# Moving the last two value-row transposes of the prompt attention phase to other PSUM banks, and reordering the vector engine's early modulation work in the query projection

A Trainium2 kernel in raw Bass, reviewed for correctness before it was run.

## The reference

~~~python
import math
import jax, jax.numpy as jnp
from jax import lax
import numpy as np
D_MODEL = 2048
BATCH = 1
SEQ = 512
DEPTH = 1
DEC_BATCH = 8
DEC_SEQ = 8
PAST_LEN = 256
PAGE_SIZE = 128
D_ATT = D_MODEL // 2
HD_A = 64
H_A = D_ATT // (2 * HD_A)
H_M = 4
D_MV = D_MODEL // 2
DV_M = D_MV // H_M
DK_M = DV_M // 2
D_MQK = H_M * DK_M
CHUNK = 64
QBLK = 128
EPS = 1e-6
SPLITS = (D_ATT, D_ATT, D_ATT, D_ATT, D_MQK, D_MQK, D_MV, D_MV, D_MV, H_M, H_M, D_MODEL, D_MODEL)
D_IN = 4 * D_ATT + 2 * D_MQK + 3 * D_MV + 2 * H_M + 2 * D_MODEL
kernel_name = 'hybrid_diffattn_mlstm_step'
def rmsnorm(x, g):
    xf = x.astype(jnp.float32)
    xf = xf * lax.rsqrt(jnp.mean(xf * xf, axis=-1, keepdims=True) + EPS)
    return (xf * g.astype(jnp.float32)).astype(x.dtype)
def split_in(u):
    idx = [int(i) for i in np.cumsum(SPLITS)[:-1]]
    return jnp.split(u, idx, axis=-1)
def alibi_slopes():
    return 2.0 ** (-8.0 * jnp.arange(1, H_A + 1, dtype=jnp.float32) / H_A)
def diff_attention(q, k, v, q_pos, k_pos, lam):
    s = jnp.einsum('bqhcd,bkhcd->bhcqk', q.astype(jnp.float32), k.astype(jnp.float32)) * (HD_A ** -0.5)
    dist = (q_pos[:, None] - k_pos[None, :]).astype(jnp.float32)
    bias = -alibi_slopes()[:, None, None, None] * dist[None, None]
    s = jnp.where(k_pos[None, :] <= q_pos[:, None], s + bias, -jnp.inf)
    p = jax.nn.softmax(s, axis=-1)
    a = p[:, :, 0] - lam * p[:, :, 1]
    return jnp.einsum('bhqk,bkhe->bqhe', a.astype(v.dtype), v)
def mlstm_chunk(carry, xs):
    C, n, m = carry
    q, k, v, ig, lf = xs
    L = q.shape[2]
    b = jnp.cumsum(lf, axis=-1)
    a = b + m[..., None]
    causal = jnp.tril(jnp.ones((L, L), dtype=bool))
    dmat = jnp.where(causal, b[..., :, None] - b[..., None, :] + ig[..., None, :], -jnp.inf)
    m_t = jnp.maximum(a, jnp.max(dmat, axis=-1))
    s = jnp.einsum('bhtk,bhsk->bhts', q, k) * jnp.exp(dmat - m_t[..., None])
    inter = jnp.exp(a - m_t)
    num = inter[..., None] * jnp.einsum('bhtk,bhvk->bhtv', q, C) + jnp.einsum('bhts,bhsv->bhtv', s, v)
    den = inter * jnp.einsum('bhtk,bhk->bht', q, n) + jnp.sum(s, axis=-1)
    h = num / jnp.maximum(jnp.abs(den), jnp.exp(-m_t))[..., None]
    m_new = m_t[..., -1]
    wk = jnp.exp(b[..., -1:] - b + ig - m_new[..., None])
    decay = jnp.exp(a[..., -1] - m_new)
    C_new = decay[..., None, None] * C + jnp.einsum('bhs,bhsv,bhsk->bhvk', wk, v, k)
    n_new = decay[..., None] * n + jnp.einsum('bhs,bhsk->bhk', wk, k)
    return (C_new, n_new, m_new), h
def mlstm(q, k, v, ig, lf, C0, n0, m0):
    B, T = q.shape[:2]
    L = math.gcd(T, CHUNK)
    nc = T // L
    def to_chunks(x):
        x = jnp.moveaxis(x.astype(jnp.float32), 2, 1)
        x = x.reshape(x.shape[:2] + (nc, L) + x.shape[3:])
        return jnp.moveaxis(x, 2, 0)
    xs = (to_chunks(q), to_chunks(k), to_chunks(v), to_chunks(ig), to_chunks(lf))
    carry0 = (C0.astype(jnp.float32), n0.astype(jnp.float32), m0.astype(jnp.float32))
    (C1, n1, m1), h = lax.scan(mlstm_chunk, carry0, xs)
    h = jnp.moveaxis(h, 0, 2).reshape(B, H_M, T, DV_M)
    return jnp.transpose(h, (0, 2, 1, 3)).astype(q.dtype), C1, n1, m1
def attend_prompt(q, k_rows, v_rows, lam):
    B, T = q.shape[:2]
    nb = T // QBLK
    k = k_rows.reshape(B, T, H_A, 2, HD_A)
    pos = jnp.arange(T, dtype=jnp.int32)
    qb = jnp.moveaxis(q.reshape(B, nb, QBLK, H_A, 2, HD_A), 1, 0)
    pb = pos.reshape(nb, QBLK)
    out = lax.map(lambda args: diff_attention(args[0], k, v_rows, args[1], pos, lam), (qb, pb))
    return jnp.moveaxis(out, 0, 1).reshape(B, T, H_A, 2 * HD_A)
def attend_sample(q, k_rows, v_rows, lam, cache_k, cache_v, page_table):
    Bd, T = q.shape[:2]
    past_len = page_table.shape[1] * PAGE_SIZE
    k_past = cache_k[page_table].reshape(Bd, past_len, H_A, 2 * HD_A)
    v_past = cache_v[page_table].reshape(Bd, past_len, H_A, 2 * HD_A)
    k_all = jnp.concatenate([k_past.astype(k_rows.dtype), k_rows], axis=1).reshape(Bd, past_len + T, H_A, 2, HD_A)
    v_all = jnp.concatenate([v_past.astype(v_rows.dtype), v_rows], axis=1)
    q_pos = past_len + jnp.arange(T, dtype=jnp.int32)
    k_pos = jnp.arange(past_len + T, dtype=jnp.int32)
    return diff_attention(q, k_all, v_all, q_pos, k_pos, lam)
def sublayer(x, c, attend, C0, n0, m0, lam, lam_init, w_ada, b_ada, norm_pre, norm_post, w_in,
             b_igate, b_fgate, attn_head_norm, mlstm_head_norm, w_br_a, w_br_m, w_out):
    B, T, _ = x.shape
    mod = jax.nn.silu(c) @ w_ada + b_ada
    shift, scale, gate = jnp.split(mod[:, None, :], 3, axis=-1)
    h = rmsnorm(x, norm_pre) * (1 + scale) + shift
    u = h @ w_in
    q_a, k_a, v_a, z_a, q_m, k_m, v_m, o_m, z_m, i_m, f_m, g_a, g_m = split_in(u)
    q_a = q_a.reshape(B, T, H_A, 2, HD_A)
    k_rows = k_a.reshape(B, T, H_A, 2 * HD_A)
    v_rows = v_a.reshape(B, T, H_A, 2 * HD_A)
    att = attend(q_a, k_rows, v_rows, lam)
    att = rmsnorm(att, attn_head_norm.reshape(H_A, 2 * HD_A)) * (1 - lam_init)
    y_a = (att.reshape(B, T, D_ATT) * jax.nn.silu(z_a)) @ w_br_a
    qm = q_m.reshape(B, T, H_M, DK_M)
    km = k_m.reshape(B, T, H_M, DK_M) * (DK_M ** -0.5)
    vm = v_m.reshape(B, T, H_M, DV_M)
    ig = (i_m + b_igate).astype(jnp.float32)
    lf = jax.nn.log_sigmoid((f_m + b_fgate).astype(jnp.float32))
    hm, C1, n1, m1 = mlstm(qm, km, vm, ig, lf, C0, n0, m0)
    hm = rmsnorm(hm, mlstm_head_norm.reshape(H_M, DV_M)).reshape(B, T, D_MV)
    y_m = (jax.nn.sigmoid(o_m) * hm * jax.nn.silu(z_m)) @ w_br_m
    y = (jax.nn.sigmoid(g_a) * y_a + jax.nn.sigmoid(g_m) * y_m) @ w_out
    out = x + gate * rmsnorm(y, norm_post)
    return out, k_rows, v_rows, C1, n1, m1
def setup_inputs(seed: int = 0) -> dict:
    key = jax.random.key(seed)
    ks = jax.random.split(key, 28)
    n_pages = PAST_LEN // PAGE_SIZE
    n_used = DEC_BATCH * n_pages
    n_pool = n_used + max(1, n_used // 4)
    page_table = jax.random.permutation(ks[0], n_pool)[:n_used].astype(jnp.int32).reshape(DEC_BATCH, n_pages)
    nrm = jax.random.normal
    f32 = jnp.float32
    return {
        'x_prompt': nrm(ks[1], (BATCH, SEQ, D_MODEL), f32),
        'x_sample': nrm(ks[2], (DEC_BATCH, DEC_SEQ, D_MODEL), f32),
        'cache_k': nrm(ks[3], (DEPTH, n_pool, PAGE_SIZE, H_A, 2 * HD_A), f32),
        'cache_v': nrm(ks[4], (DEPTH, n_pool, PAGE_SIZE, H_A, 2 * HD_A), f32),
        'state_C': 0.1 * nrm(ks[5], (DEPTH, DEC_BATCH, H_M, DV_M, DK_M), f32),
        'state_n': 0.5 * nrm(ks[6], (DEPTH, DEC_BATCH, H_M, DK_M), f32),
        'state_m': nrm(ks[7], (DEPTH, DEC_BATCH, H_M), f32),
        'page_table': page_table,
        'c_prompt': nrm(ks[8], (BATCH, D_MODEL), f32),
        'c_sample': nrm(ks[9], (DEC_BATCH, D_MODEL), f32),
        'w_ada': 0.5 * D_MODEL ** -0.5 * nrm(ks[10], (DEPTH, D_MODEL, 3 * D_MODEL), f32),
        'b_ada': 0.02 * nrm(ks[11], (DEPTH, 3 * D_MODEL), f32),
        'norm_pre': 1.0 + 0.05 * nrm(ks[12], (DEPTH, D_MODEL), f32),
        'norm_post': 1.0 + 0.05 * nrm(ks[13], (DEPTH, D_MODEL), f32),
        'w_in': D_MODEL ** -0.5 * nrm(ks[14], (DEPTH, D_MODEL, D_IN), f32),
        'b_igate': 0.1 * nrm(ks[15], (DEPTH, H_M), f32),
        'b_fgate': jnp.linspace(3.0, 6.0, H_M, dtype=f32) + 0.1 * nrm(ks[16], (DEPTH, H_M), f32),
        'lambda_q1': 0.1 * nrm(ks[17], (DEPTH, HD_A), f32),
        'lambda_k1': 0.1 * nrm(ks[18], (DEPTH, HD_A), f32),
        'lambda_q2': 0.1 * nrm(ks[19], (DEPTH, HD_A), f32),
        'lambda_k2': 0.1 * nrm(ks[20], (DEPTH, HD_A), f32),
        'attn_head_norm': 1.0 + 0.05 * nrm(ks[21], (DEPTH, D_ATT), f32),
        'mlstm_head_norm': 1.0 + 0.05 * nrm(ks[22], (DEPTH, D_MV), f32),
        'w_br_a': D_ATT ** -0.5 * nrm(ks[23], (DEPTH, D_ATT, D_MODEL), f32),
        'w_br_m': D_MV ** -0.5 * nrm(ks[24], (DEPTH, D_MV, D_MODEL), f32),
        'w_out': D_MODEL ** -0.5 * nrm(ks[25], (DEPTH, D_MODEL, D_MODEL), f32),
    }
def reference(x_prompt, x_sample, cache_k, cache_v, state_C, state_n, state_m, page_table, c_prompt, c_sample,
              w_ada, b_ada, norm_pre, norm_post, w_in, b_igate, b_fgate, lambda_q1, lambda_k1, lambda_q2,
              lambda_k2, attn_head_norm, mlstm_head_norm, w_br_a, w_br_m, w_out):
    xp, xs = x_prompt, x_sample
    kp_l, vp_l, Cp_l, np_l, mp_l = [], [], [], [], []
    ks_l, vs_l, Cs_l, ns_l, ms_l = [], [], [], [], []
    for layer in range(DEPTH):
        lam_init = 0.8 - 0.6 * math.exp(-0.3 * layer)
        lam = (jnp.exp(jnp.dot(lambda_q1[layer], lambda_k1[layer]).astype(jnp.float32))
               - jnp.exp(jnp.dot(lambda_q2[layer], lambda_k2[layer]).astype(jnp.float32)) + lam_init)
        weights = (w_ada[layer], b_ada[layer], norm_pre[layer], norm_post[layer], w_in[layer], b_igate[layer],
                   b_fgate[layer], attn_head_norm[layer], mlstm_head_norm[layer], w_br_a[layer], w_br_m[layer],
                   w_out[layer])
        B = xp.shape[0]
        C0 = jnp.zeros((B, H_M, DV_M, DK_M), jnp.float32)
        n0 = jnp.zeros((B, H_M, DK_M), jnp.float32)
        m0 = jnp.zeros((B, H_M), jnp.float32)
        xp, kp, vp, Cp, n_p, mp = sublayer(xp, c_prompt, attend_prompt, C0, n0, m0, lam, lam_init, *weights)
        ck, cv = cache_k[layer], cache_v[layer]
        att_s = lambda q, k, v, lm: attend_sample(q, k, v, lm, ck, cv, page_table)
        xs, k_s, v_s, Cs, n_s, ms = sublayer(xs, c_sample, att_s, state_C[layer], state_n[layer], state_m[layer],
                                             lam, lam_init, *weights)
        kp_l.append(kp); vp_l.append(vp); Cp_l.append(Cp); np_l.append(n_p); mp_l.append(mp)
        ks_l.append(k_s); vs_l.append(v_s); Cs_l.append(Cs); ns_l.append(n_s); ms_l.append(ms)
    return (xp, xs,
            jnp.stack(kp_l), jnp.stack(vp_l), jnp.stack(Cp_l), jnp.stack(np_l), jnp.stack(mp_l),
            jnp.stack(ks_l), jnp.stack(vs_l), jnp.stack(Cs_l), jnp.stack(ns_l), jnp.stack(ms_l))
_drawn_inputs = setup_inputs
def setup_inputs(seed=0):
    import zlib
    import numpy as np
    out = dict(_drawn_inputs(seed))
    spreads = {}
    factors = {'norm_post': 3.851,
     'b_igate': 8.0,
     'lambda_q1': 4.645,
     'lambda_k1': 8.0,
     'lambda_q2': 8.0,
     'lambda_k2': 8.0,
     'attn_head_norm': 4.725,
     'mlstm_head_norm': 6.974}
    for name, (base, spread) in spreads.items():
        noise = np.random.default_rng([zlib.crc32(name.encode()), seed]).standard_normal(out[name].shape)
        drawn = base * np.exp(spread * noise) if base else spread * noise
        out[name] = __import__('jax').numpy.asarray(drawn.astype(out[name].dtype))
    for name, factor in factors.items():
        out[name] = (out[name] * factor).astype(out[name].dtype)
    return out
~~~

## The kernel before

This version passed the check below.

Parts that the change does not touch are left out, as marked.

~~~python
import math
from contextlib import ExitStack
import concourse.bass as bass
from concourse import mybir
F32 = mybir.dt.float32
F32R = mybir.dt.float32r
I32 = mybir.dt.int32
ALU = mybir.AluOpType
ACT = mybir.ActivationFunctionType
AX = mybir.AxisListType
P = 128
D = 2048
KT = D // P
TP = 512
NB = 8
TS = 8
NS = NB * TS
T = TP + NS
HALF = T // 2
GSPLIT = 256
KG = KT // 2
V0 = 4 * KG - 4
QN = 4 * KG
NT = TP // P
HA = 8
DH = 64
HM = 4
DV = 256
DATT = HA * P
DMV = HM * DV
DMQK = HM * P
PAGES = 2
EPS = 1e-6
LAM_INIT = 0.8 - 0.6 * math.exp(-0.3 * 0)
NEG = -1e30
LOW = -3e38
SLOPE = [2.0 ** (-8.0 * (h + 1) / HA) for h in range(HA)]
COL_QA = 0
COL_KA = DATT
COL_VA = 2 * DATT
COL_ZA = 3 * DATT
COL_QM = 4 * DATT
COL_KM = COL_QM + DMQK
COL_VM = COL_KM + DMQK
COL_OM = COL_VM + DMV
COL_ZM = COL_OM + DMV
COL_IF = COL_ZM + DMV
COL_GA = COL_IF + 2 * HM
COL_GM = COL_GA + D
CW = 256
NG = KT // 2
LOOKAHEAD = 3
LAST_ORDER = (0, 4, 1, 2, 3)
RING = 4
A0 = 11 * NG + 5
STEPS = HA * NT
AW = 512
AQ = 4
ADA_CHUNKS = 8
ADA_SLOTS = 4
ADA_N = ADA_CHUNKS * AQ
GATE_CHUNKS = 4
GATE_LOADS = {NG * (5 + i) + at: (ADA_CHUNKS + 1 + i) * AQ + r for i in range(GATE_CHUNKS - 1) for r, at in enumerate((5, 6, 8, 10))}
GATE_LOADS.update({NG * 4 + 7: ADA_N + 2, NG * 5: ADA_N + 3})
PH_PAIRS = [(COL_QA, 4), (COL_KA, 4), (COL_VA, 4), (COL_QM, 4), (COL_VM, 4), (COL_ZA, 4), (COL_OM, 4), (COL_ZM, 4)]
PAIRS1 = 32
S_F = PAIRS1 * NG
QW = 4 * P
BR_BLOCKS = (4, 4, 0, 0)
BR_BEFORE = (0, 6, 12, 14)
FQ = 4
FGRAN = 3 * KT
S_G = S_F + FQ * FGRAN
S_END = S_G + FQ * KT
MATS = [(i, kind, S_F + FGRAN * i + first, n) for i in range(FQ) for kind, first, n in
# ... lines 76 to 96 left out
def build(nc, x_prompt, x_sample, cache_k, cache_v, state_C, state_n, state_m, page_table, c_prompt, c_sample,
# ... lines 98 to 104 left out
    row_scratch = nc.dram_tensor("row_scratch", [2, HM, TP], F32, kind="Internal").ap()
    y_scratch = nc.dram_tensor("y_scratch", [KT, P, T], F32, kind="Internal").ap()
    ctx = ExitStack()
    with ctx:
# ... lines 109 to 124 left out
        def ps(name, shape):
            return ctx.enter_context(nc.psum_tensor(name, shape, F32))
        def sem(name):
            return ctx.enter_context(nc.semaphore(name))
# ... lines 129 to 206 left out
        V_PRE, V_POST, V_ADA, V_HA, V_HM = 0, 16, 32, 80, 88
# ... lines 208 to 365 left out
        def _(sp):
# ... lines 367 to 379 left out
            def gate_load(n):
                i, r = n // AQ - ADA_CHUNKS, n % AQ
                sp.wait_ge(ada_used, n - ADA_SLOTS + 1)
                if n == ADA_N + 2:
                    for cb in range(2):
                        sp.wait_ge(bank_free[cb], V0 + 4)
                col = 2 * D + i * AW
                for half in range(2):
# ... lines 388 to 459 left out
            for nth, tt in enumerate(LAST_ORDER):
                dst = y_prompt[0, tt * P:(tt + 1) * P, :] if tt < NT else y_sample.rearrange("b t d -> (b t) d")
                for half in range(2):
                    sp.wait_ge(fin_done, 2 * nth + half + 1)
                    cols = slice(half * D // 2, (half + 1) * D // 2)
                    sp.dma_start(dst[:, cols], y_tok[0:dst.shape[0], tt, cols]).then_inc(stores, 16)
            sp.wait_ge(stores, 32 * (NT + 1))
        @nc_block.tensor
        def _(pe):
            def mm(out, lhsT, rhs, start=True, stop=True):
                return nc.tensor.matmul(out, lhsT, rhs, start=start, stop=stop, skip_group_check=True)
            def granule(slot, hi, lo, kt, first, last, free, second=None, rows=None):
                done = None
                for cb in range(2):
                    if cb and rows is not None:
                        ada_rows(mod_rows, rows, AQ)
                    if first and free is not None:
                        pe.wait_ge(bank_free[cb], free)
                    for t in range(2):
                        if t and not cb and second is not None:
                            pe.wait_ge(*second)
                        wh = w_hi[:, slot, t, cb * P:(cb + 1) * P]
                        wl = w_lo[:, slot, t, cb * P:(cb + 1) * P]
                        for n, (w, h) in enumerate(((wh, hi), (wh, lo), (wl, hi))):
                            for a in range(2):
                                done = mm(gemm[:, cb, a, 0:HALF], w, h[:, kt + t, a * HALF:(a + 1) * HALF],
                                          start=first and t == 0 and n == 0, stop=last and t == 1 and n == 2)
                    if last and cb == 0:
                        done.then_inc(block0_done, 1)
                done.then_inc(gemm_used, 1)
            def to_tokens(src, ready, free, dst=None):
                pe.wait_ge(*ready)
                pe.wait_ge(*free)
                for j in range(NT):
                    nc.tensor.transpose(bank_s[:, 0, j * P:(j + 1) * P], src[:, j * P:(j + 1) * P], ident[:])
                nc.tensor.transpose(bank_s[0:NS, 1, 0:P], src[:, TP:T], ident[:]).then_inc(dst, 1)
            def ada_round(n):
                c, r = n // AQ, n % AQ
                if r == 0 and c:
                    pe.wait_ge(row_out, c)
                pe.wait_ge(ada_ready[n % ADA_SLOTS], 32 * (n // ADA_SLOTS + 1))
                for t in range(AQ):
                    done = mm(bank_a[32 * t:32 * t + 32, 0:AW], c_pad[:, AQ * r + t, :], ada_slot(n)[:, t, :],
                              start=r == 0, stop=r == AQ - 1)
                done.then_inc(ada_used, 1)
            def ada_rows(rows, n, blocks):
                pe.wait_ge(row_out, n + 1)
                if not isinstance(n, int) or n:
                    pe.wait_ge(mod_done, n)
                for b in range(blocks):
                    done = nc.tensor.transpose(bank_o[:, b * P:(b + 1) * P], rows[:, b * P:(b + 1) * P], ident[:])
                done.then_inc(row_tp, 1)
            pe.wait_ge(const_ready, 1)
            pe.wait_ge(in_c, 32)
            for kt in range(KT):
                done = nc.tensor.transpose(bank_a[:, kt * 9:(kt + 1) * 9], c_rows[:, kt * P:(kt + 1) * P], ident[0:9, 0:9])
            done.then_inc(ct_ready, 1)
            def x_to_features(tt):
                pe.wait_ge(x_normed, tt + 1)
                n = P if tt < NT else NS
# ... lines 520 to 570 left out
            pe.wait_ge(in_vec, 16 * 5)
            nc.tensor.transpose(bank_o[:, 0:96], vec_in[:], ident[0:96, 0:96]).then_inc(ct_ready, 1)
            x_to_features(1)
            x_to_features(2)
# ... lines 575 to 597 left out
            for g in range(NG):
# ... lines 599 to 603 left out
                if g == 4:
                    pe.wait_ge(mod_done, ADA_CHUNKS + GATE_CHUNKS)
                    pe.wait_ge(gate_vec, 4)
                    pe.wait_ge(tok_done, 8)
                    pe.wait_ge(const_ready, 3)
                    for i in range(NT):
                        mm(bank_o[0:HM, i * P:TP], lf[:, i, :], tri[:, 0:TP - i * P], start=i == 0, stop=i == NT - 1)
                    mm(bank_a[0:HM, 0:NS], lf[0:NS, NT, :], tri_bd[:])
                    for i in range(NT):
                        nc.tensor.transpose(bank_s[0:HM, 1, i * P:(i + 1) * P], gt[:, i, 0:HM], ident[:])
                    nc.tensor.transpose(bank_a[0:HM, NS:2 * NS], gt[0:NS, NT, 0:HM], ident[0:NS, 0:NS]).then_inc(rows_ps, 1)
            with pe.Fori(9, 11) as p:
                for g in range(NG):
# ... lines 617 to 621 left out
            def scores(s):
                h, qb = s // NT, s % NT
                n = (qb + 1) * P
                if s:
                    pe.wait_ge(sc_max, s)
                for c in range(2):
                    done = mm(bank_s[:, c, 0:n], q_att[c * DH:(c + 1) * DH, h, qb * P:n], k_att[c * DH:(c + 1) * DH, h, 0:n])
                done.then_inc(sc_ps, 1)
            def weights_t(s):
                qb = s % NT
                pe.wait_ge(a_ready, s + 1)
                if s:
                    pe.wait_ge(at_sb, s)
                for kb in range(qb + 1):
                    done = nc.tensor.transpose(bank_a[:, kb * P:(kb + 1) * P], e_map[:, s % 2, 0, kb * P:(kb + 1) * P], ident[:])
                done.then_inc(at_ps, 1)
            def values(s):
                h, qb = s // NT, s % NT
                pe.wait_ge(at_sb, s + 1)
                if s:
                    pe.wait_ge(pv_sb, s)
                for kb in range(qb + 1):
                    done = mm(bank_o[:, 0:P], v_att[:, kb, h * P:(h + 1) * P], a_t[:, kb * P:(kb + 1) * P],
                              start=kb == 0, stop=kb == qb)
                done.then_inc(pv_ps, 1)
            for x in range(11 * NG, 16 * NG):
                p, g = x // NG, x % NG
                in_granule(p, g)
                if 0 <= x - A0 - 2 < STEPS:
                    weights_t(x - A0 - 2)
                if 0 <= x - A0 - 3 < STEPS:
                    values(x - A0 - 3)
                if p in (11, 12) and g < 2:
                    if p == 12:
                        pe.wait_ge(sc_max, x - A0)
                    to_tokens(stage[:, g, :], (bank_free[g], V0 + p), (tok_done, 2 * (p - 5) + g), tok_ps)
                    if p == 12:
                        pe.wait_ge(tok_done, 2 * (p - 5) + g + 1)
                if x == A0:
                    pe.wait_ge(k_kept, HA)
                if x == 11 * NG + 4:
                    pe.wait_ge(rows_exp, 1)
                    pe.wait_ge(tok_done, 14)
                    for i in range(NT + 1):
                        n = P if i < NT else NS
                        nc.tensor.transpose(bank_s[0:n, 1, 4 * i:4 * i + 4], row_g[:, i * P:i * P + n], ident[0:HM, 0:HM])
                        nc.tensor.transpose(bank_s[0:n, 1, 32 + 4 * i:36 + 4 * i], row_y[:, i * P:i * P + n], ident[0:HM, 0:HM])
                    nc.tensor.transpose(bank_s[0:NB, 1, 64:68], row_s[:, 3 * NS:3 * NS + NB], ident[0:HM, 0:HM]).then_inc(rows_tok_ps, 1)
                    pe.wait_ge(rows_tok, 1)
                if 0 <= x - A0 < STEPS:
                    scores(x - A0)
            def keys_t(b, half):
                pe.wait_ge(in_k, 32 * (b + 1))
                if b or half:
                    pe.wait_ge(kt_sb, 2 * b + half)
                if not half and b:
                    pe.wait_ge(an_r, 2 * b - 1)
                if not b and not half:
                    pe.wait_ge(sc_max, STEPS)
                for j in range(4):
                    for pg in range(PAGES):
                        h = 4 * half + j
# ... lines 684 to 686 left out
            def scores_s(b):
# ... lines 688 to 692 left out
                else:
                    pe.wait_ge(at_sb, STEPS)
                for hh in range(2):
                    for j in range(4):
# ... lines 697 to 705 left out
            def weights_s(b):
# ... lines 707 to 710 left out
                else:
                    pe.wait_ge(pv_sb, STEPS)
                for kb in range(PAGES):
                    nc.tensor.transpose(bank_o[:, kb * P:(kb + 1) * P], e_smp[:, kb * P:(kb + 1) * P], ident[:])
                nc.tensor.transpose(bank_o[0:NS, 2 * P:3 * P], e_smp[:, 2 * P:2 * P + NS], ident[:]).then_inc(as_ps, 1)
            def values_s(b):
                pe.wait_ge(as_sb, b + 1)
# ... lines 718 to 762 left out
            for x in range(16 * NG, 24 * NG):
# ... lines 764 to 780 left out
                if c < 32:
# ... lines 782 to 786 left out
                    if c % 4 == 3:
                        pe.wait_ge(kt_sb, 2 * b + 2)
                        if p >= 17:
                            pe.wait_ge(tok_done, 17 + 2 * (p - 17) + g // 4)
                        norm_sum(b, bank_s[:, 0, :])
                if d >= 0:
# ... lines 793 to 808 left out
                    if 2 <= q < 6:
                        if q == 3:
                            if hd:
                                pe.wait_ge(mst_sb, hd)
                            else:
                                pe.wait_ge(tok_done, 24)
                                pe.wait_ge(pvs_sb, NB)
                        if q > 2:
# ... lines 817 to 821 left out
            def smp_bcast(hd):
# ... lines 823 to 825 left out
                pe.wait_ge(in_n0, 16)
                nc.tensor.transpose(bank_o[:, 192:192 + NB], n0[:, hd, :], ident[0:NB, 0:NB]).then_inc(sb_ps, 1)
            def smp_states_t(hd, lot):
                pe.wait_ge(in_c0[lot], 64 * (hd + 1))
# ... lines 830 to 909 left out
            def wide_granule(m, slot, of, first, last):
                hi, lo, both = of
                for b in range(4):
                    if first:
                        pe.wait_ge(bank_free[b // 2], V0 + 32 + (2 * m - 1 + b % 2 if m else 0))
                    wh, wl = (w[:, b * P:(b + 1) * P] for w in wide(slot))
                    for n, (w, h) in enumerate(((wh, hi), (wh, lo), (wl, hi))):
# ... lines 917 to 950 left out
            def out_quad(q, kts):
                m = 4 * FQ + q
                for kt in range(kts):
# ... lines 954 to 959 left out
                    for tt in range(NT):
                        if first:
                            pe.wait_ge(bank_free[tt // 2], V0 + 32 + 2 * m - 1 + tt % 2)
                        rows = slice(tt * P, (tt + 1) * P)
                        for n, (h, w) in enumerate(((hi, wh), (lo, wh), (hi, wl))):
# ... lines 965 to 992 left out
        def _(act):
# ... lines 994 to 1003 left out
            def block_ready(p, cb):
                act.wait_ge(*((block0_done, V0 + p + 1) if cb == 0 else (gemm_used, NG * (p + 1))))
            def inv_root(dst, src, scale, signal, nth, bias=None):
                go(dst, src, ACT.Ln, scale=scale, bias=eps[:, 0:1] if bias is None else bias).then_inc(signal, 1)
                act.wait_ge(signal, 2 * nth + 1)
                go(dst, dst, ACT.Exp, scale=-0.5).then_inc(signal, 1)
            act.dma_start(c_rows[0:1, :], c_prompt).then_inc(in_c, 16)
            act.dma_start(c_rows[1:9, :], c_sample).then_inc(in_c, 16)
            for dst, src in ((V_PRE, norm_pre), (V_POST, norm_post), (V_ADA, b_ada), (V_HA, attn_head_norm), (V_HM, mlstm_head_norm)):
                n = src.shape[1] // P
                act.dma_start(vec_in[dst:dst + n, :], src[0].rearrange("(n p) -> n p", p=P)).then_inc(in_vec, 16)
            act.wait_ge(pad_ready, 1)
            act.dma_start(w_pad[:, :, 0:8], w_in2[:, COL_IF:COL_IF + 8].rearrange("(k p) c -> p k c", p=P)).then_inc(in_wif, 16)
# ... lines 1017 to 1042 left out
            for n in range(QN):
# ... lines 1044 to 1046 left out
                if c == 0:
                    for cb in range(2):
                        act.wait_ge(*((block0_done, n + 1) if cb == 0 else (gemm_used, n + 1)))
                        go(halves(q_acc[2 * v + cb][:]), block(cb), scale=DH ** -0.5).then_inc(bank_free[cb], 1)
                split_hi((n + LOOKAHEAD) % RING, (n + LOOKAHEAD) // RING, n + LOOKAHEAD)
            def to_stage(dst, p, cb, n, scale=1.0):
                block_ready(p, cb)
                act.wait_ge(tok_ps, n)
                go(halves(dst[:, cb, :]), block(cb), scale=scale).then_inc(bank_free[cb], 1)
            for g in range(NG):
                ahead(4, g)
# ... lines 1058 to 1065 left out
            for cb in range(2):
                block_ready(4, cb)
                go(halves(stage[:, cb, :]), block(cb)).then_inc(bank_free[cb], 1)
            with act.Fori(5, 8) as p:
                for g in range(NG):
# ... lines 1071 to 1080 left out
            for x in range(11 * NG, 16 * NG):
# ... lines 1082 to 1090 left out
                if 0 <= s < STEPS:
                    n = (s % NT + 1) * P
                    act.wait_ge(at_ps, s + 1)
                    if s:
                        act.wait_ge(pv_ps, s)
                    go(a_t[:, 0:n], bank_a[:, 0:n]).then_inc(at_sb, 1)
                s = x - A0 - 4
                if 0 <= s < STEPS:
                    act.wait_ge(pv_ps, s + 1)
                    go(att[:, s // NT, s % NT * P:(s % NT + 1) * P], bank_o[:, 0:P]).then_inc(pv_sb, 1)
                s = x - A0 - 1
                if 0 <= s < STEPS:
                    n = (s % NT + 1) * P
                    act.wait_ge(sc_max, s + 1)
                    for c in range(2):
                        done = go(e_map[:, s % 2, c, 0:n], e_map[:, s % 2, c, 0:n], ACT.Exp, bias=nmx[:, s % 2, c:c + 1],
                                  accum_out=rsum[:, s % 2, c:c + 1])
                    done.then_inc(sc_exp, 1)
                if g == NG - 1:
                    for cb in range(2):
                        block_ready(p, cb)
                        if p == 11:
                            act.wait_ge(tok_ps, 13 + cb)
                            dst, scale = stage[:, cb, :], 1.0
                        elif p < 14:
                            dst, scale = q_mls[:, 2 * (p - 12) + cb, :], 1.0
                        else:
                            dst, scale = k_mls[:, 2 * (p - 14) + cb, :], P ** -0.5
                        go(halves(dst), block(cb), scale=scale).then_inc(bank_free[cb], 1)
            for x in range(16 * NG, 24 * NG):
                p, g = x // NG, x % NG
                c, d = x - 16 * NG, x - 20 * NG
                ahead(p, g)
                if x == 16 * NG:
                    act.wait_ge(pv_ps, STEPS)
                    go(att[:, HA - 1, TP - P:TP], bank_o[:, 0:P]).then_inc(pv_sb, 1)
                b = c // 4
                if c < 32 and c % 4 in (1, 2):
# ... lines 1129 to 1145 left out
                if c < 32 and c % 4 == 3:
# ... lines 1147 to 1150 left out
                    else:
                        act.wait_ge(pv_sb, STEPS)
                    go(sq_att[:], att[:, b, 0:TP], ACT.Square).then_inc(an_sq, 1)
                if d == 4:
# ... lines 1155 to 1177 left out
                if g == NG - 1:
# ... lines 1179 to 1182 left out
                    for cb in range(2):
                        block_ready(p, cb)
                        if p < 20:
                            act.wait_ge(tok_ps, 16 + 2 * (p - 16) + cb - 1)
                            if p == 16:
                                act.wait_ge(sc_max, STEPS)
                            go(halves(v_stage[:, cb, :]), block(cb)).then_inc(bank_free[cb], 1)
                        else:
                            if p > 20:
# ... lines 1192 to 1198 left out
            for x in range(24 * NG, 28 * NG):
# ... lines 1200 to 1229 left out
                if g == NG - 1:
                    for cb in range(2):
                        block_ready(p, cb)
                        act.wait_ge(z_used, 2 * (p - 20) + cb - 1)
                        go(halves(z_act[:, cb, :]), block(cb), ACT.Tanh, scale=0.5).then_inc(bank_free[cb], 1)
            act.wait_ge(sss_ps, HM)
            inv_root(d_s[:], bank_a[:, 384:384 + NS], 1.0 / DV, sr_ready, HM - 1)
# ... lines 1237 to 1280 left out
            def square(m, q, tt, before):
                act.wait_ge(block0_done, V0 + 32 + 4 * m + tt + 1)
                if before:
                    act.wait_ge(yq_done, before)
                go(y_junk[:], gemm[:, tt // 2, tt % 2, :], ACT.Square, accum_out=y_ssq[:, tt, q:q + 1]).then_inc(yq_done, 1)
            act.wait_ge(c_outs[0], 64 * HM)
            for x in range(S_F, S_END):
# ... lines 1288 to 1312 left out
                elif kt == n - 1:
                    for b in range(4):
                        if kind in ("ga", "gm"):
                            if kind == "ga" and b == 0 and i:
                                act.wait_ge(y_stored, 64 * i)
                            act.wait_ge(block0_done, V0 + 32 + 4 * m + b + 1)
                            go((g_a if kind == "ga" else g_m)[:, b, 0:TP], gemm[:, b // 2, b % 2, :], ACT.Tanh, scale=0.5).then_inc(bank_free[b // 2], 1)
                        if kind == "out":
                            square(m, i, b, 5 * i + b)
                    copy_s(m, x)
        @nc_block.vector
        def _(dve):
            V = nc.vector
# ... lines 1326 to 1343 left out
            def norm_x(tt):
# ... lines 1345 to 1348 left out
                V.tensor_scalar(x_tile[tt][0:n, :], x_tile[tt][0:n, :], rinv[0:n, tt:tt + 1], None, ALU.mult)\
                 .then_inc(x_normed, 1)
            def row_copy(dst, src, p):
                dve.wait_ge(ada_used, AQ * (p + 1))
                V.tensor_copy(dst, src).then_inc(row_out, 1)
            def quarters(b, blocks):
                return bank_o[:, b * P:(b + blocks) * P].rearrange("p (b t x) -> p b x t", t=AQ, x=32)[:, :, 0:9, :]
# ... lines 1356 to 1367 left out
            def ss_rows(c):
                row_copy(mod_rows[:], bank_a[:, 0:AW], c)
            def ss_out(c):
                dve.wait_ge(row_tp, c + 1)
                for part in range(2):
# ... lines 1373 to 1384 left out
            def q_sum(c, v, n, cb):
                dve.wait_ge(*((block0_done, 4 * c + v + 1) if cb == 0 else (gemm_used, n + 1)))
                acc = q_acc[2 * v + cb]
                dst = acc[:] if c < KG - 1 else q_att[:, 2 * v + cb, :]
                V.scalar_tensor_tensor(halves(dst), block(cb), DH ** -0.5, halves(acc[:]), ALU.mult, ALU.add).then_inc(bank_free[cb], 1)
            norm_x(0)
            norm_x(1)
# ... lines 1392 to 1406 left out
            dve.wait_ge(x_out_d, 2 * (NT + 1))
            def make_h(j):
                dve.wait_ge(mod_done, j + 1)
                for t in range(2):
                    kt = 2 * j + t
                    link(V.tensor_scalar(s1[:, t, :], mod_ss[:, KT + kt, :], 1.0, vec_t[:, V_PRE + kt:V_PRE + kt + 1], ALU.add, ALU.mult))
                if j:
                    dve.wait_ge(gates_mm, j)
                    dve.wait_ge(h_hi_made, 2 * j)
                    dve.wait_ge(h_lo_made, 2 * j)
                for t in range(2):
                    kt = 2 * j + t
                    x3 = xn_t[:, kt, TP:T].rearrange("p (b t) -> p b t", b=NB)
                    h3 = h_tmp[:, t, TP:T].rearrange("p (b t) -> p b t", b=NB)
                    V.tensor_scalar(h_tmp[:, t, 0:TP], xn_t[:, kt, 0:TP], s1[:, t, 0:1], mod_ss[:, kt, 0:1], ALU.mult, ALU.add)
                    link(V.tensor_tensor(h3, x3, bcast(s1[:, t, 1:9], TS), ALU.mult))
                    V.tensor_tensor(h3, h3, bcast(mod_ss[:, kt, 1:9], TS), ALU.add).then_inc(h_made, 1)
            make_h(0)
            h_low(0)
            for n in range(1, LOOKAHEAD):
                early_lo(n)
            for n in range(QN):
                c, v = n // 4, n % 4
                more = c < KG - 1
                if v == 3 and more:
                    h_low(c + 1)
                early_lo(n + LOOKAHEAD)
                if c:
                    q_sum(c, v, n, 0)
                if v == (1 if c else 2) and more:
                    ss_out(c + 1)
                    if not c:
                        make_h(1)
                if c:
                    q_sum(c, v, n, 1)
                if v == (0 if c else 1) and more:
                    ss_rows(c + 1)
                if n == QN - 4:
                    dve.wait_ge(gates_mm, NG)
                    V.tensor_copy(g_rows[0:2 * 32, :], bank_s[0:2 * 32, 1, 0:GSPLIT + NS])
                    V.tensor_copy(g_rows[2 * 32:P, :], bank_s[2 * 32:P, 1, 0:GSPLIT + NS]).then_inc(gate_vec, 1)
            def keep(p, cb, blk):
                dve.wait_ge(bank_free[cb], V0 + p + 1)
                V.tensor_copy(k_att[:, blk, :], stage[:, cb, :]).then_inc(k_kept, 1)
            def tok_k(n):
                dve.wait_ge(tok_ps, n + 1)
                if not isinstance(n, int) or n:
                    dve.wait_ge(k_out, 32 * n)
                V.tensor_copy(k_tok[:, 0:NT, :], bank_s[:, 0, :].rearrange("p (a k) -> p a k", a=NT))
                V.tensor_copy(k_tok[0:NS, NT, :], bank_s[0:NS, 1, 0:P]).then_inc(tok_done, 1)
            def tok_v(prompt, sample, n, blk):
                dve.wait_ge(tok_ps, n + 1)
                V.tensor_copy(prompt[:, :, bass.ds(blk * P, P)], bank_s[:, 0, :].rearrange("p (a k) -> p a k", a=NT))
                V.tensor_copy(sample[:, bass.ds(blk * P, P)], bank_s[0:NS, 1, 0:P]).then_inc(tok_done, 1)
            for g in range(NG):
                ahead(4, g)
                if g == 0:
                    dve.wait_ge(gates_mm, NG + 1)
                    dve.wait_ge(in_small, 64)
                    link(V.memset(gt[:], 0.0))
                    V.tensor_tensor(gt[:, 0:NT, :], bank_s[:, 0, 0:8 * NT].rearrange("p (a c) -> p a c", c=8),
                                    bias8[:].unsqueeze(1).to_broadcast([P, NT, 8]), ALU.add)
                    link(V.tensor_tensor(gt[0:NS, NT, :], bank_s[0:NS, 0, 8 * NT:8 * NT + 8], bias8[0:NS, :], ALU.add))
                    V.scalar_tensor_tensor(lf[:], gt[:, :, HM:8], -1.0, gt[:, :, HM:8], ALU.mult, ALU.max).then_inc(gate_vec, 1)
                    V.tensor_scalar(lf2[:], gt[:, :, HM:8], 0.0, None, ALU.min)
                    dve.wait_ge(in_lam, 64)
                    for n in range(2):
                        link(V.tensor_tensor(lam_p[:], lam_v[:, 2 * n, :], lam_v[:, 2 * n + 1, :], ALU.mult))
                        link(V.tensor_reduce(lam_s[:, n:n + 1], lam_p[:], AX.X, ALU.add))
                    V.tensor_scalar(g02[:], vec_t[:, V_HA:V_HA + HA], 1.0 - LAM_INIT, None, ALU.mult).then_inc(lam_dot, 1)
                if g == 2:
                    dve.wait_ge(gate_act, 1)
                    V.tensor_scalar(lf[:], lf[:], 1.0, None, ALU.add).then_inc(gate_vec, 1)
                    dve.wait_ge(lam_exp, 1)
                    link(V.tensor_tensor(neglam[:, 0:1], lam_s[:, 3:4], lam_s[:, 2:3], ALU.subtract))
                    link(V.tensor_scalar(neglam[:, 0:1], neglam[:, 0:1], -LAM_INIT, None, ALU.add))
                if g == 4:
                    dve.wait_ge(gate_act, 2)
# ... lines 1485 to 1498 left out
            for p in range(5, 8):
                k_pair(p)
            def running_max(k, src, dst):
                V.tensor_copy(dst[:, 0:k], src[:, 0:k])
                d3, s3 = (r[:, TP:T].rearrange("p (b t) -> p b t", b=NB) for r in (dst, src))
# ... lines 1504 to 1537 left out
                for g in range(NG):
                    ahead(p, g)
                    if g in (1, 2):
                        tok_v(v_att, v_smp[0:NS, :], 2 * (p - 5) + g - 1, 2 * (p - 9) + g - 1)
            def mls_finish(hd):
                dve.wait_ge(mr_ready, 2 * hd + 2)
                for r in range(2):
                    blk = 2 * hd + r
                    done = V.scalar_tensor_tensor(hm[:, blk, 0:TP], hm[:, blk, 0:TP], vec_t[:, V_HM + blk:V_HM + blk + 1], hm_sq[:, 0, :],
                                                  ALU.mult, ALU.mult)
                done.then_inc(mh_done, 1)
            def weigh_keys(hd):
                link(V.tensor_tensor(wkm_lot[:], wkm[:, 0:4], wkm[:, 4:8], ALU.add))
                V.tensor_tensor(kw_s[:], k_tok_s[:].unsqueeze(1).to_broadcast([NS, 4, P]),
                                bcast(wkm_lot[:], P), ALU.mult).then_inc(kw_ready, 1)
            def smp_finish(hd):
                dve.wait_ge(sr_ready, 2 * hd + 2)
                for r in range(2):
                    blk = 2 * hd + r
                    done = V.scalar_tensor_tensor(hm[:, blk, TP:T], hm[:, blk, TP:T], vec_t[:, V_HM + blk:V_HM + blk + 1], d_s[:],
                                                  ALU.mult, ALU.mult)
                done.then_inc(shm_done, 1)
            for x in range(11 * NG, 16 * NG):
                p, g = x // NG, x % NG
                if p in (11, 12) and g in (1, 2):
                    tok_v(v_att, v_smp[0:NS, :], 2 * (p - 5) + g - 1, 2 * (p - 9) + g - 1)
                if x == 11 * NG + 5:
                    dve.wait_ge(rows_tok_ps, 1)
                    V.tensor_copy(g_tok[:, 0:NT, :], bank_s[:, 1, 0:16].rearrange("p (a h) -> p a h", h=HM))
                    V.tensor_copy(g_tok[0:NS, NT, :], bank_s[0:NS, 1, 16:20])
                    V.tensor_copy(wk_tok[:, 0:NT, :], bank_s[:, 1, 32:48].rearrange("p (a h) -> p a h", h=HM))
                    V.tensor_copy(wk_tok[0:NS, NT, :], bank_s[0:NS, 1, 48:52])
                    V.tensor_copy(dec_tok[:], bank_s[0:NB, 1, 64:68]).then_inc(rows_tok, 1)
                s = x - A0 - 1
                if 0 <= s < STEPS:
                    n = (s % NT + 1) * P
                    if s == 0:
                        dve.wait_ge(dist_made, 1)
                        dve.wait_ge(k_out, 32 * HA)
                    if s % NT == 0:
                        link(V.tensor_scalar(alibi[:], dist[:], -SLOPE[s // NT], None, ALU.mult))
                    dve.wait_ge(sc_ps, s + 1)
                    if s > 1:
                        dve.wait_ge(at_ps, s - 1)
                    for c in range(2):
                        link(V.tensor_tensor_reduce(e_map[:, s % 2, c, 0:n], bank_s[:, c, 0:n], alibi[:, TP - n:TP], 1.0, LOW,
                                                    ALU.add, ALU.max, mx[:, s % 2, c:c + 1]))
                    V.tensor_scalar(nmx[:, s % 2, :], mx[:, s % 2, :], -1.0, None, ALU.mult).then_inc(sc_max, 1)
                s = x - A0 - 2
                if 0 <= s < STEPS:
                    n = (s % NT + 1) * P
# ... lines 1589 to 1595 left out
            for x in range(16 * NG, 24 * NG):
# ... lines 1597 to 1706 left out
                if g == NG - 1 and p >= 20:
                    if p == 20:
                        dve.wait_ge(an_sq, 9)
                    for cb in range(2):
                        blk = 2 * (p - 20) + cb
                        dve.wait_ge(z_tanh, blk + 1)
                        V.scalar_tensor_tensor(halves(z_act[:, cb, :]), halves(z_act[:, cb, :]), 1.0, block(cb), ALU.add, ALU.mult)\
                         .then_inc(bank_free[cb], 1)
                        dve.wait_ge(bank_free[cb], V0 + p + 1)
                        V.scalar_tensor_tensor(att[:, blk, :], z_act[:, cb, :], 0.5, att[:, blk, :], ALU.mult, ALU.mult).then_inc(z_used, 1)
            for x in range(24 * NG, 28 * NG):
# ... lines 1718 to 1762 left out
                if g == NG - 1:
                    for cb in range(2):
                        blk = 2 * (p - 24) + cb
                        dve.wait_ge(bank_free[cb], V0 + p + 1)
                        V.tensor_scalar(o_smp[:, blk, :], z_act[:, cb, TP:T], 1.0, None, ALU.add)
                        V.scalar_tensor_tensor(hm[:, blk, 0:TP], z_act[:, cb, 0:TP], 1.0, hm[:, blk, 0:TP], ALU.add, ALU.mult).then_inc(z_used, 1)
# ... lines 1769 to 1775 left out
            for p in range(28, 32):
# ... lines 1777 to 1790 left out
                for cb in range(2):
                    blk = 2 * (p - 28) + cb
                    dve.wait_ge(z_tanh, 2 * (p - 24) + cb + 1)
                    V.scalar_tensor_tensor(halves(z_act[:, cb, :]), halves(z_act[:, cb, :]), 1.0, block(cb), ALU.add, ALU.mult)\
                     .then_inc(bank_free[cb], 1)
                    dve.wait_ge(bank_free[cb], V0 + p + 1)
                    dve.wait_ge(br_lo, had + bras)
                    V.scalar_tensor_tensor(z_act[:, cb, :], z_act[:, cb, :], 0.25, hm[:, blk, :], ALU.mult, ALU.mult).then_inc(prod_ready, 1)
# ... lines 1799 to 1806 left out
            def mix(kind, m):
                for b in range(4):
                    dve.wait_ge(block0_done, V0 + 32 + 4 * m + b + 1)
                    dve.wait_ge(bank_free[b // 2], V0 + 32 + 2 * (m - 2) + b % 2 + 1)
                    g = (g_a if kind == "ya" else g_m)[:, b, 0:TP]
                    ins = V.scalar_tensor_tensor(g, g, 1.0, gemm[:, b // 2, b % 2, :], ALU.add, ALU.mult)
                    ins.then_inc(bank_free[b // 2], 1)
                    if kind == "ym":
                        dve.wait_ge(bank_free[b // 2], V0 + 32 + 2 * m + b % 2 + 1)
                        V.tensor_tensor(g_a[:, b, 0:TP], g_a[:, b, 0:TP], g, ALU.add).then_inc(mix_ready, 1)
            def halves_sum(dst, m):
                dve.wait_ge(s_folded, m + 1)
                dve.wait_ge(s_used, 2 * m)
                V.tensor_reduce(dst, bank_s[:, 1, :].rearrange("p (b h t) -> p b t h", b=4, h=2), AX.X, ALU.add).then_inc(s_used, 1)
            def mix_s(kind, m):
                s_sum = s_copy[:, 0:4 * NS].rearrange("p (b t) -> p b t", b=4)
# ... lines 1823 to 1832 left out
            def gated(q, tt, squared):
                dve.wait_ge(yq_done, squared)
                dve.wait_ge(gate_rows, 3 * q + 3)
                V.tensor_tensor(y_tok[:, tt, q * QW:(q + 1) * QW], gemm[:, tt // 2, tt % 2, :], y_gate[:, 0, :], ALU.mult).then_inc(bank_free[tt // 2], 1)
            def gated_s(q):
                dve.wait_ge(yq_done, 5 * q + (5 if q < FQ - 1 else 2))
# ... lines 1839 to 1903 left out
        def _(pool):
            G = nc.gpsimd
# ... lines 1906 to 2126 left out
_IN = ["x_prompt", "x_sample", "cache_k", "cache_v", "state_C", "state_n", "state_m", "page_table", "c_prompt", "c_sample",
       "w_ada", "b_ada", "norm_pre", "norm_post", "w_in", "b_igate", "b_fgate", "lambda_q1", "lambda_k1", "lambda_q2",
       "lambda_k2", "attn_head_norm", "mlstm_head_norm", "w_br_a", "w_br_m", "w_out"]
_OUT = [(1, TP, D), (NB, TS, D), (1, 1, TP, HA, P), (1, 1, TP, HA, P), (1, 1, HM, DV, P), (1, 1, HM, P), (1, 1, HM),
        (1, NB, TS, HA, P), (1, NB, TS, HA, P), (1, NB, HM, DV, P), (1, NB, HM, P), (1, NB, HM)]
def kernel(**inputs):
# ... lines 2133 to 2137 left out
    for name in _IN:
        a = np.ascontiguousarray(inputs[name])
        arrays["in_" + name] = a
        args.append(nc.dram_tensor("in_" + name, a.shape, mybir.dt.from_np(a.dtype), kind="ExternalInput").ap())
    for n, shape in enumerate(_OUT):
        args.append(nc.dram_tensor(f"out_{n}", shape, F32, kind="ExternalOutput").ap())
# ... lines 2144 to 2147 left out
~~~

## The change

During pair 12 the value rows are transposed to token order while prompt attention steps are already running. The change sends these transposes through `bank_a` and `bank_o` instead of `bank_s`, so `scores` no longer waits for the vector engine to drain them. The `tok_done` wait moves to the next trip's `weights_t`, and new waits on `at_sb` and `pv_sb` protect the borrowed banks. Separately, the vector engine runs `ss_out(1)` and `make_h(1)` before `early_lo(5)`, so the second slice of `h` is ready sooner.

~~~diff
--- before.py
+++ after.py
@@ -486,14 +486,16 @@
                                           start=first and t == 0 and n == 0, stop=last and t == 1 and n == 2)
                     if last and cb == 0:
                         done.then_inc(block0_done, 1)
                 done.then_inc(gemm_used, 1)
-            def to_tokens(src, ready, free, dst=None):
+            def to_tokens(src, ready, free, dst=None, banks=(bank_s[:, 0, :], bank_s[:, 1, :]), second=None):
                 pe.wait_ge(*ready)
                 pe.wait_ge(*free)
                 for j in range(NT):
-                    nc.tensor.transpose(bank_s[:, 0, j * P:(j + 1) * P], src[:, j * P:(j + 1) * P], ident[:])
-                nc.tensor.transpose(bank_s[0:NS, 1, 0:P], src[:, TP:T], ident[:]).then_inc(dst, 1)
+                    nc.tensor.transpose(banks[0][:, j * P:(j + 1) * P], src[:, j * P:(j + 1) * P], ident[:])
+                if second is not None:
+                    pe.wait_ge(*second)
+                nc.tensor.transpose(banks[1][0:NS, 0:P], src[:, TP:T], ident[:]).then_inc(dst, 1)
             def ada_round(n):
                 c, r = n // AQ, n % AQ
                 if r == 0 and c:
                     pe.wait_ge(row_out, c)
@@ -647,17 +649,19 @@
             for x in range(11 * NG, 16 * NG):
                 p, g = x // NG, x % NG
                 in_granule(p, g)
                 if 0 <= x - A0 - 2 < STEPS:
+                    if p == 12 and 1 <= g < 3:
+                        pe.wait_ge(tok_done, 2 * (p - 5) + g)
                     weights_t(x - A0 - 2)
                 if 0 <= x - A0 - 3 < STEPS:
                     values(x - A0 - 3)
-                if p in (11, 12) and g < 2:
-                    if p == 12:
-                        pe.wait_ge(sc_max, x - A0)
+                if p == 11 and g < 2:
                     to_tokens(stage[:, g, :], (bank_free[g], V0 + p), (tok_done, 2 * (p - 5) + g), tok_ps)
-                    if p == 12:
-                        pe.wait_ge(tok_done, 2 * (p - 5) + g + 1)
+                if p == 12 and g < 2:
+                    pe.wait_ge(at_sb, x - A0 - 1)
+                    to_tokens(stage[:, g, :], (bank_free[g], V0 + p), (tok_done, 2 * (p - 5) + g), tok_ps,
+                              (bank_a[:], bank_o[:, P:2 * P]), (pv_sb, x - A0 - 2))
                 if x == A0:
                     pe.wait_ge(k_kept, HA)
                 if x == 11 * NG + 4:
                     pe.wait_ge(rows_exp, 1)
@@ -1429,15 +1433,16 @@
                 c, v = n // 4, n % 4
                 more = c < KG - 1
                 if v == 3 and more:
                     h_low(c + 1)
+                if n == 2:
+                    ss_out(1)
+                    make_h(1)
                 early_lo(n + LOOKAHEAD)
                 if c:
                     q_sum(c, v, n, 0)
-                if v == (1 if c else 2) and more:
+                if c and v == 1 and more:
                     ss_out(c + 1)
-                    if not c:
-                        make_h(1)
                 if c:
                     q_sum(c, v, n, 1)
                 if v == (0 if c else 1) and more:
                     ss_rows(c + 1)
@@ -1453,12 +1458,12 @@
                 if not isinstance(n, int) or n:
                     dve.wait_ge(k_out, 32 * n)
                 V.tensor_copy(k_tok[:, 0:NT, :], bank_s[:, 0, :].rearrange("p (a k) -> p a k", a=NT))
                 V.tensor_copy(k_tok[0:NS, NT, :], bank_s[0:NS, 1, 0:P]).then_inc(tok_done, 1)
-            def tok_v(prompt, sample, n, blk):
+            def tok_v(prompt, sample, n, blk, banks=(bank_s[:, 0, :], bank_s[:, 1, :])):
                 dve.wait_ge(tok_ps, n + 1)
-                V.tensor_copy(prompt[:, :, bass.ds(blk * P, P)], bank_s[:, 0, :].rearrange("p (a k) -> p a k", a=NT))
-                V.tensor_copy(sample[:, bass.ds(blk * P, P)], bank_s[0:NS, 1, 0:P]).then_inc(tok_done, 1)
+                V.tensor_copy(prompt[:, :, bass.ds(blk * P, P)], banks[0].rearrange("p (a k) -> p a k", a=NT))
+                V.tensor_copy(sample[:, bass.ds(blk * P, P)], banks[1][0:NS, 0:P]).then_inc(tok_done, 1)
             for g in range(NG):
                 ahead(4, g)
                 if g == 0:
                     dve.wait_ge(gates_mm, NG + 1)
@@ -1558,10 +1563,12 @@
                                                   ALU.mult, ALU.mult)
                 done.then_inc(shm_done, 1)
             for x in range(11 * NG, 16 * NG):
                 p, g = x // NG, x % NG
-                if p in (11, 12) and g in (1, 2):
+                if p == 11 and g in (1, 2):
                     tok_v(v_att, v_smp[0:NS, :], 2 * (p - 5) + g - 1, 2 * (p - 9) + g - 1)
+                if p == 12 and g in (1, 2):
+                    tok_v(v_att, v_smp[0:NS, :], 2 * (p - 5) + g - 1, 2 * (p - 9) + g - 1, (bank_a[:], bank_o[:, P:2 * P]))
                 if x == 11 * NG + 5:
                     dve.wait_ge(rows_tok_ps, 1)
                     V.tensor_copy(g_tok[:, 0:NT, :], bank_s[:, 1, 0:16].rearrange("p (a h) -> p a h", h=HM))
                     V.tensor_copy(g_tok[0:NS, NT, :], bank_s[0:NS, 1, 16:20])
~~~

## The check

The check is the build for the chip, then a run in the instruction-level simulator with its race detector on. The run must end, and the outputs must be finite and agree with the reference within bounds. The ways it can end:

A. it passes
B. a data race: two accesses to the same memory (SBUF, PSUM or DRAM) that nothing orders, a PSUM bank conflict among them
C. a semaphore race: a wait that different increments can meet, or an increment or clear that is not ordered with a wait and can change what the wait sees
D. deadlock or hang: instructions wait on each other for ever, whether the build finds the cycle, the simulator stops, or the run times out
E. NaN or inf turns up in an output or on the way
F. wrong values: finite, but they differ from the reference by more than the check allows
G. a read of memory that was never written or still holds another tile's data, or an access out of bounds
H. the build refuses the kernel: no space, an operand or instruction that the hardware rules do not allow, or a check of the builder such as low-precision accumulation
I. the chip stops the program with an error

## The review, before the run

Numbers: NG = 8, A0 = 93, STEPS = 32. The changed trips are x = 96, 97 and 98 on the tensor engine and x = 97 and 98 on the vector engine.

**`bank_a`, earlier reader.** At x = 96 the tensor engine issues `weights_t(1)` and `values(0)`, then waits `at_sb >= 2`. The scalar engine's copy of step 1 out of `bank_a` is therefore finished before the transposes overwrite it. At x = 97 the wait is 3, which covers step 2.

**`bank_o`, earlier reader.** `second` is `pv_sb >= 1` at x = 96 and `pv_sb >= 2` at x = 97. These cover `values(0)` and `values(1)`, the last writes before each transpose. The borrowed columns 128:256 are disjoint from `bank_o[:, 0:P]`. Engine collisions go by bank and quadrant, so the wait is needed, and it is there.

**Next writers of both banks.** `tok_v` for n = 14 raises `tok_done` to 15, and n = 15 raises it to 16. `pe.wait_ge(tok_done, 2 * (p - 5) + g)` gives 15 before `weights_t(2)` at x = 97 and 16 before `weights_t(3)` at x = 98. `values(1)` and `values(2)` follow those waits in program order. The scalar engine's next reads need `at_ps` and `pv_ps` counts raised after them, so it cannot meet the vector engine's reads.

**`bank_s`.** `scores(3)` and `scores(4)` keep `sc_max >= s`. The tokens no longer touch this bank in pair 12, so dropping both old waits is sound.

**Deadlock, the least trusted place.** The tensor engine at x = 96 now needs `pv_sb >= 1`, which the scalar engine raises at x = 97 (`s = x - A0 - 4`). Its `a_t` copy precedes that in the same trip, and the offset of that copy is not shown.

- An offset of 2 would make the copy wait for `at_ps >= 3` and hang.
- That offset is ruled out by the old version. The copy would wait for `values(x-A0-3)`, which itself waits for the `pv_sb` raised later in the same scalar trip.
- An offset of 4 would leave step 31 outside the loop.
- The offset is therefore 3. The scalar engine at x = 97 needs only `at_ps >= 2` and `pv_ps >= 1`, both already issued.

Its preceding `Exp` of step 2 needs `scores(2)` from x = 95. `ahead` at x = 97 should prepare granule 100 in the slot of granule 96, which is consumed before `to_tokens`. At x = 97 the same chain holds: `Exp` of step 3 needs `scores(3)`, issued at x = 96. The unseen loads and stores on the other queues leave a small doubt.

**Vector engine reorder.** `make_h(1)` waits for `mod_done`, `gates_mm`, `h_hi_made` and `h_lo_made`, so overwriting `h_tmp` never relied on `early_lo(5)`. `ss_out(1)` waits for `row_tp >= 2`. The rows were copied at n = 1, as before. Low parts through granule 4 exist by then. Granule 4 already needs slice 1 of `h`, so everything `make_h(1)` waits for lies before granule 5 on the tensor engine. No cycle arises. For c >= 1 the calls are unchanged.

**Counts.** `tok_ps` and `tok_done` still gain one per block, so later thresholds stand.

**Shapes.** `bank_a[:]` serves 512 columns elsewhere and splits into 4 × 128. The sample transpose is [64, 128] in `bank_o[0:64, 128:256]`, and the reader slices the same range. Defaults keep `bank_s` for every other call.

**Values.** The tensor engine first reads `v_att` heads 6 and 7 from step 24 on, well after `tok_done >= 16`. `stage` is refilled at the end of pair 11 behind `tok_ps` and `block_ready`; the scalar engine's pair 12 drain goes to `q_mls`. The arithmetic is unchanged.

Chances: A 88%, B 3%, C 1%, D 5%, E 0.5%, F 1%, G 0.5%, H 0.7%, I 0.3%.

Forecast: A

## The result

The version passed the check. It also gave the right result on a Trainium2 chip.

## An earlier try

An earlier version of this change failed with a data race:

~~~text
PsumBankConflict: PSUM bank conflict (core 0): PE WRITE(bank_o) and the earlier Activation READ(bank_o) both use PSUM bank 7, partitions 0-31, and nothing orders them: the earlier instruction is Activation instruction #181 and engine PE is only synchronized with Activation instructions through #180. Two engines may not access one 2048-byte PSUM bank within the same 32-partition quadrant at the same time, reads included and whether or not their bytes overlap (here partitions 0-127 on Activation and 0-63 on PE): the bank is one single-ported RAM per partition and the hardware does not arbitrate. On trn2 the NEFF runs to completion and NRT reports TRAINIUM_NC_ERROR_TYPE_PSUM_COLLISION (NRT_EXEC_COMPLETED_WITH_ERR, code 1004), a colliding read can return corrupted data and a colliding Activation or DVE write is mostly dropped; measured for every pairing of a PE write, an Activation read or write and a DVE read or write in one block, clean across quadrants and across banks. Order the two with a semaphore wait, or put them on different banks. (neuron-cc's scheduler fences such pairs, in a pass concourse does not run; Tile serializes the accesses to each PSUM bank.)
[cut]
~~~

From that version to this one:

~~~diff
--- before.py
+++ after.py
@@ -481,23 +481,25 @@
                         wh = w_hi[:, slot, t, cb * P:(cb + 1) * P]
                         wl = w_lo[:, slot, t, cb * P:(cb + 1) * P]
                         for n, (w, h) in enumerate(((wh, hi), (wh, lo), (wl, hi))):
                             for a in range(2):
                                 done = mm(gemm[:, cb, a, 0:HALF], w, h[:, kt + t, a * HALF:(a + 1) * HALF],
                                           start=first and t == 0 and n == 0, stop=last and t == 1 and n == 2)
                     if last and cb == 0:
                         done.then_inc(block0_done, 1)
                 done.then_inc(gemm_used, 1)
-            def to_tokens(src, ready, free, dst=None, banks=(bank_s[:, 0, :], bank_s[:, 1, :])):
+            def to_tokens(src, ready, free, dst=None, banks=(bank_s[:, 0, :], bank_s[:, 1, :]), second=None):
                 pe.wait_ge(*ready)
                 pe.wait_ge(*free)
                 for j in range(NT):
                     nc.tensor.transpose(banks[0][:, j * P:(j + 1) * P], src[:, j * P:(j + 1) * P], ident[:])
+                if second is not None:
+                    pe.wait_ge(*second)
                 nc.tensor.transpose(banks[1][0:NS, 0:P], src[:, TP:T], ident[:]).then_inc(dst, 1)
             def ada_round(n):
                 c, r = n // AQ, n % AQ
                 if r == 0 and c:
                     pe.wait_ge(row_out, c)
                 pe.wait_ge(ada_ready[n % ADA_SLOTS], 32 * (n // ADA_SLOTS + 1))
                 for t in range(AQ):
                     done = mm(bank_a[32 * t:32 * t + 32, 0:AW], c_pad[:, AQ * r + t, :], ada_slot(n)[:, t, :],
                               start=r == 0, stop=r == AQ - 1)
@@ -652,19 +654,19 @@
                         pe.wait_ge(tok_done, 2 * (p - 5) + g)
                     weights_t(x - A0 - 2)
                 if 0 <= x - A0 - 3 < STEPS:
                     values(x - A0 - 3)
                 if p == 11 and g < 2:
                     to_tokens(stage[:, g, :], (bank_free[g], V0 + p), (tok_done, 2 * (p - 5) + g), tok_ps)
                 if p == 12 and g < 2:
                     pe.wait_ge(at_sb, x - A0 - 1)
                     to_tokens(stage[:, g, :], (bank_free[g], V0 + p), (tok_done, 2 * (p - 5) + g), tok_ps,
-                              (bank_a[:], bank_o[:, P:2 * P]))
+                              (bank_a[:], bank_o[:, P:2 * P]), (pv_sb, x - A0 - 2))
                 if x == A0:
                     pe.wait_ge(k_kept, HA)
                 if x == 11 * NG + 4:
                     pe.wait_ge(rows_exp, 1)
                     pe.wait_ge(tok_done, 14)
                     for i in range(NT + 1):
                         n = P if i < NT else NS
                         nc.tensor.transpose(bank_s[0:n, 1, 4 * i:4 * i + 4], row_g[:, i * P:i * P + n], ident[0:HM, 0:HM])
                         nc.tensor.transpose(bank_s[0:n, 1, 32 + 4 * i:36 + 4 * i], row_y[:, i * P:i * P + n], ident[0:HM, 0:HM])
~~~

## Which parts matter

Each of these was run through the same check:

- the change without its part at lines 494 to 495 (from `nc.tensor.transpose(bank_s[:, 0, j * P:(j + 1) * P], src[:, j * P:(j +`) of the kernel before: failed with a data race ("PsumBankConflict: PSUM bank conflict (core 0): DVE READ(bank_o) and the earlier Activation READ(bank_o) both use PSUM bank 7, partitions 0-31, and nothing orders them: the earlier instruction is Activation instruction #181 and engine DVE is only synchronized with Activation instructions through #180. Two engines may not access one 2048-byte PSUM bank within the same 32-partition quadrant at the same time, reads included and whether or not their bytes overlap (here partitions 0-127 on Activation and 0-63 on DVE): the bank is one single-ported RAM per part")
- the change without its part at lines 651 to 659 (from `weights_t(x - A0 - 2)`) of the kernel before: failed with a data race ("PsumBankConflict: PSUM bank conflict (core 0): DVE READ(bank_a) and the earlier Activation READ(bank_a) both use PSUM bank 6, partitions 0-31, and nothing orders them: the earlier instruction is Activation instruction #180 and engine DVE is only synchronized with Activation instructions through #176. Two engines may not access one 2048-byte PSUM bank within the same 32-partition quadrant at the same time, reads included and whether or not their bytes overlap (here partitions 0-127 on Activation and 0-127 on DVE): the bank is one single-ported RAM per par")
- the change without its part at lines 1457 to 1564 (from `def tok_v(prompt, sample, n, blk):`) of the kernel before: failed with a data race ("PsumBankConflict: PSUM bank conflict (core 0): DVE READ(bank_s) and the earlier PE WRITE(bank_s) both use PSUM bank 4, partitions 0-31, and nothing orders them: the earlier instruction is PE instruction #2812 and engine DVE is only synchronized with PE instructions through #2811. Two engines may not access one 2048-byte PSUM bank within the same 32-partition quadrant at the same time, reads included and whether or not their bytes overlap (here partitions 0-127 on PE and 0-127 on DVE): the bank is one single-ported RAM per partition and the hardware does ")

## Why

The riskiest trips are x = 96 and 97 on the tensor engine. A0 is 93, so there `x - A0` is 3 and 4. Two banks that attention was already using now also hold value tokens.

**`bank_o` against the scalar engine's read.** `values(0)` is issued at x = 96 and fills `bank_o[:, 0:P]`. The scalar engine copies it to `att` and then raises `pv_sb`. The token transpose writes columns 128:256 of the same bank, partitions 0-63.
- Disjoint columns do not help, because the conflict is counted by bank and quadrant.
- The order comes from `pe.wait_ge(*second)` with `(pv_sb, x - A0 - 2)`, which is 1 at x = 96 and 2 at x = 97.
- The earlier try differs only in lacking this wait. It failed with "PE WRITE(bank_o) and the earlier Activation READ(bank_o)". This is the cleanest evidence here.
- `at_sb` could not stand in for it. In the scalar code the `a_t` copy comes before the `att` copy, so `at_sb >= 2` says nothing of the read that follows.

**`bank_a` against the scalar engine's read.** `pe.wait_ge(at_sb, x - A0 - 1)` is 2 and then 3. It covers the copies of steps 1 and 2, the last readers before each overwrite. Without that line the transposes would be unordered with those copies (not run by itself).

**The vector engine's reads.** `tok_v` waits only for `tok_ps`, which the last transpose raises. That transpose follows both tensor-engine waits, so the vector engine inherits the order. The run without lines 494 to 495 shows this. It sends the writes back to `bank_s` and also drops the `pv_sb` wait. The vector engine then collided on `bank_o`, while its earlier copy from `bank_a` in the same `tok_v` was not reported.

**The next writers.** `pe.wait_ge(tok_done, 2 * (p - 5) + g)` is 15 before `weights_t(2)` and 16 before `weights_t(3)`. `values(1)` and `values(2)` come later in the same stream. The scalar engine's next reads need `at_ps` and `pv_ps` counts raised after those waits. The wait puts `weights_t` after the vector engine's read of `bank_a`. No run drops it alone, and `weights_t` also waits for `a_ready`, whose raise lies in lines left out, so whether another order would remain is not shown.

**`bank_s` without the old waits.** Writer and reader moved together, so `scores` needs only its own `sc_max`. When `tok_v` alone stayed on `bank_s`, the run failed with "DVE READ(bank_s) and the earlier PE WRITE(bank_s)". When the tensor engine's part stayed old and `tok_v` moved, the vector engine collided with the scalar engine on `bank_a`.

**No cycle.** At x = 96 the tensor engine waits for `at_sb >= 2` and `pv_sb >= 1`. The `att` copy of step 0 is in the scalar engine's x = 97 trip and needs `pv_ps >= 1`. The `a_t` copy of step 1 needs `at_ps >= 2` and `pv_ps >= 1`. `weights_t(1)` and `values(0)` raise those counts before the tensor engine waits.

**The reorder on the vector engine.** At n = 2, `ss_out(1)` still follows `ss_rows(1)` of n = 1, and `make_h(1)` keeps its four waits (`mod_done`, `gates_mm`, `h_hi_made`, `h_lo_made`). Had the block stood early in trip n = 1, the vector engine would wait for `row_tp` ahead of its own `ss_rows(1)`. The transposes behind `row_tp` wait for the `row_out` which that call raises: a hang (not run).

**Not settled.** Leaving out the whole tensor-engine hunk mixes bank choice with waits, so it tests neither the `at_sb` nor the `tok_done` line alone. No run isolates the reorder. The scalar copy's trip offset lies in lines left out.

## On a chip

The result states that this version gave the right values on a Trainium2 chip. One such run does not cover every timing: the Trainium skill's PSUM page records that reads close to an overlap can come back wrong even when no collision error is raised, so the safety rests on the waits in the code.

## The review in hindsight

The forecast was right. The deciding step was on `bank_o`: "Engine collisions go by bank and quadrant, so the wait is needed, and it is there." It did not take the separate columns as protection, and it matched `pv_sb >= 1` and `>= 2` to `values(0)` and `values(1)`. The earlier try, which lacks exactly that wait, failed there.

The `tok_done` values of 15 and 16 were worked out and tied to the next writers. The transitive order for the scalar engine through later `at_ps` and `pv_ps` counts was also stated.

The deadlock argument was sound. It derived the unseen offset of the `a_t` copy from waits that are visible, ruling out 2 by a cycle in the old version and 4 by the loop's end.

No real flaw is visible. It named deadlock as the least trusted place, while every failing run shown was a bank conflict. That is a matter of ranking: none of the runs shown hung.

## What to carry to other kernels

When data moves to a PSUM bank that another pipeline uses, list every engine that reads or writes that bank and check what orders each access against the others, even for disjoint columns: the Trainium skill's PSUM page counts collisions by bank and quadrant, reads included. A wait on one copy does not cover the next copy in the same engine's stream; here waiting for `at_sb` left the following `bank_o` read open until `pv_sb` was added. Move writer and reader together, since each half alone produced a bank conflict.
